# A change to a kernel

A Trainium2 kernel in raw Bass. Each change is traced through the code before it is run; then its result is given, and at the end why.

## The inputs

From the reference program:

~~~python
D_MODEL = 1024
BATCH = 1
SEQ = 512
DEPTH = 2
N_MIXERS = 2
HEAD_DIM = 64
V_DIM = 2 * HEAD_DIM
N_HEADS = D_MODEL // V_DIM
QK_WIDTH = N_HEADS * 2 * HEAD_DIM
V_WIDTH = N_HEADS * V_DIM
ROT_DIM = HEAD_DIM // 4
ROPE_THETA = 500000.0
Q_BLOCK = 128
CONV_WIDTH = 3
CONV_DIM = D_MODEL
D_FF = 4 * D_MODEL
EPS = 1e-6
N_ATTN = (DEPTH + 1) // 2
N_CONV = DEPTH // 2
N_A_LAYERS = DEPTH // 2
N_B_LAYERS = DEPTH - N_A_LAYERS
DN_ALPHA = (2 * DEPTH) ** 0.25
DN_BETA = (8 * DEPTH) ** -0.25
SSD_EXPAND = 2
SSD_D_INNER = SSD_EXPAND * D_MODEL
SSD_HEAD_DIM = 64
SSD_N_HEADS = SSD_D_INNER // SSD_HEAD_DIM
SSD_N_GROUPS = 8
SSD_HEADS_PER_GROUP = SSD_N_HEADS // SSD_N_GROUPS
SSD_D_STATE = 128
SSD_CONV = 4
SSD_CHUNK = 128
SSD_GN = SSD_N_GROUPS * SSD_D_STATE
SSD_CONV_DIM = SSD_D_INNER + 2 * SSD_GN
SSD_IN_DIM = 2 * SSD_D_INNER + 2 * SSD_GN + SSD_N_HEADS
SSD_DT_MIN = 0.001
SSD_DT_MAX = 0.1
MLA_N_HEADS = D_MODEL // 128
MLA_Q_RANK = 384
MLA_KV_RANK = 256
MLA_NOPE = 128
def setup_inputs(seed=0):
    out = dict(first_inputs(seed))
    for name, value in second_inputs(seed + 1).items():
        if name != "x":
            out[name + "_2"] = value
    return out
def setup_inputs(seed=0):
    import zlib
    import numpy as np
    out = dict(_drawn_inputs(seed))
    spreads = {}
    factors = {'attn_lambda_q2': 8.0,
     'norm_mlp_post': 3.092,
     'ssd_conv_b_2': 8.0,
     'ssd_D_2': 8.0,
     'ssd_norm_g_2': 8.0,
     'kv_norm_g_2': 8.0,
     'kv_up_k_2': 3.083,
     'q_down_proj_2': 2.676,
     'q_norm_g_2': 8.0,
     'q_up_proj_2': 2.731,
     'ffn_conv_b_2': 6.678}
    for name, (base, spread) in spreads.items():
        noise = np.random.default_rng([zlib.crc32(name.encode()), seed]).standard_normal(out[name].shape)
        drawn = base * np.exp(spread * noise) if base else spread * noise
        out[name] = __import__('jax').numpy.asarray(drawn.astype(out[name].dtype))
    for name, factor in factors.items():
        out[name] = (out[name] * factor).astype(out[name].dtype)
    return out
~~~

## The kernel

This version passes the check below. Parts that the changes do not touch are left out, as marked.

~~~python
import math
from contextlib import ExitStack, contextmanager
import numpy as np
import concourse.bass as bass
from concourse import mybir
F32 = mybir.dt.float32
F32R = mybir.dt.float32r
I32 = mybir.dt.int32
ACT = mybir.ActivationFunctionType
ALU = mybir.AluOpType
AX_X = mybir.AxisListType.X
P = 128
T = 512
TB = T // P
# ... lines 15 to 18 left out
SEED = 8
# ... lines 20 to 30 left out
GROUPS = 8
SSD_STATE = 128
SSD_H = 32
HPG = 4
PD = 64
FFN = 2816
FFN_T = FFN // P
FFN_HALVES = (10, 12)
MLA_NOPE, MLA_ROPE = 128, 64
# ... lines 40 to 43 left out
TRI = {0: (0, 0), 1: (1, 0), 2: (2, 0), 3: (1, 384)}
TRI_W = (512, 512, 256)
def vector_columns():
    at, n = {}, 0
# ... lines 48 to 51 left out
        at[name] = n
        n += k
# ... lines 54 to 61 stand in the diff
class Stage:
# ... lines 63 to 72 left out
        self.slot, self.k, self.width, self.source, self.use, self.freed = slot, k, width, source, use, freed
# ... lines 74 to 76 left out
def program(nc, a, out, sections=SECTIONS):
    ctx = ExitStack()
    V, NV = vector_columns()
    C, NC = constant_columns()
    def sb(name, shape, dt=F32):
        return ctx.enter_context(nc.sbuf_tensor(name, shape, dt))
    xT = sb("xT", [P, DT_, T])
    acc = sb("acc", [P, DT_, T])
    stg_offset = -(-nc.sbuf_base // 32) * 32
    stg = sb("stg", [P, RING, SLAB])
    wl = nc.alloc_sbuf_tensor_at("wl", [P, RING, SLAB], F32R, offset=stg_offset)
# ... lines 88 to 99 stand in the diff
    diag = sb("diag", [P, T])
    sm = sb("sm", [P, 64])
    fac = sb("fac", [P, 12])
    ln = sb("ln", [P, 16])
    ps = ctx.enter_context(nc.psum_tensor("ps", [P, 8, T], F32))
# ... lines 105 to 111 stand in the diff
    oss, ovar, orstd = sm[:, 48:52], sm[:, 52:56], sm[:, 56:60]
    subg = sm[:, 60:61]
    gather, gather2 = cb[:, 2, :], cb[:, 1, :]
# ... lines 115 to 117 left out
    def new(name):
        return ctx.enter_context(nc.semaphore(name))
    class s:
# ... lines 121 to 125 left out
        sq_sum = new("sq_sum")
# ... lines 127 to 140 left out
        bank_free = new("bank_free")
        const_in = new("const_in")
# ... lines 143 to 146 left out
        stat_used = new("stat_used")
# ... lines 148 to 155 left out
        acc_done = new("acc_done")
        out_done = new("out_done")
        squared = new("squared")
        hid_hi = new("hid_hi")
        hid_lo = new("hid_lo")
        conv_read = new("conv_read")
# ... lines 162 to 175 left out
        lam_done = new("lam_done")
# ... lines 177 to 182 stand in the diff
        v_hi = new("v_hi")
        v_lo = new("v_lo")
        scores_done = new("scores_done")
# ... lines 186 to 198 left out
        o_norm = new("o_norm")
        ot_done = new("ot_done")
        ot_hi = new("ot_hi")
        ot_lo = new("ot_lo")
# ... lines 203 to 205 left out
        cum_t = new("cum_t")
# ... lines 207 to 218 stand in the diff
        y_sq = new("y_sq")
# ... lines 220 to 225 left out
        sc_conv = new("sc_conv")
        y_copied = new("y_copied")
# ... lines 228 to 232 left out
        bc_hi = new("bc_hi")
# ... lines 234 to 241 stand in the diff
        kvq_norm = new("kvq_norm")
# ... lines 243 to 245 left out
        m_out_lo = new("m_out_lo")
# ... lines 247 to 399 left out
    def product(pe, po, lh, ll, rh, rl, start, stop):
        pe.matmul(po, lh, rh, start=start, stop=False)
        pe.matmul(po, lh, rl, start=False, stop=False)
        return pe.matmul(po, ll, rh, start=False, stop=stop)
# ... lines 404 to 651 left out
        ahead, more, sums = 4, 2, False
# ... lines 653 to 693 left out
        def __init__(self, n, width, eps, bank, bank_in=7):
# ... lines 695 to 1086 left out
    class LayerCrossing(Crossing):
        squares = gather2
        def __init__(self, gain, bias, layer, dense, last=False):
# ... lines 1090 to 1095 left out
        def bank_free(self, pe, half, n):
# ... lines 1097 to 1126 left out
        def high(self, act, half, j):
# ... lines 1128 to 1130 left out
            if self.next:
                act.activation(hh[:, j, cols], acc[:, j, cols], ACT.Identity, bias=b, scale=g).then_inc(s.h_hi, 1)
            act.activation(xT[:, j, cols], acc[:, j, cols], ACT.Identity, bias=b, scale=g).then_inc(s.x_new, 1)
# ... lines 1134 to 1136 left out
        def variance(self, dve, half):
# ... lines 1138 to 1145 left out
            dve.scalar_tensor_tensor(stat4[:, b], ps[:, bank, n0 + 2:n0 + 4], 1.0 / D, shift_sq[:, b], ALU.mult,
                                     ALU.subtract).then_inc(s.cross_var, 1)
# ... lines 1148 to 1157 left out
        def second(self, dve, half, j):
            cols, k = half_columns(half), half * DT_ + j
            m = acc[:, j, cols]
            dve.wait_ge(s.normed, self.n + 2 * k + 1)
# ... lines 1162 to 1169 stand in the diff
    POFF = {0: 0, 1: 128, 2: 384, 3: 768}
    def attended(eng_transpose, src, done):
        for kt in (0, 1, 3, 2):
            bank, off = TRI[kt]
            for b in range(kt, TB):
                end = eng_transpose(ps[:, bank, off + (b - kt) * P:off + (b - kt + 1) * P],
                                    src[:, POFF[b] + kt * P:POFF[b] + (kt + 1) * P], ident)
# ... lines 1177 to 1183 stand in the diff
            self.st, self.h = st, h
# ... lines 1185 to 1209 stand in the diff
        def values(self, pe, h):
            pe.wait_ge(s.at_lo, 3 * h + 3)
            for b in range(TB):
                for kt in range(b + 1):
                    t, off = TRI[kt]
                    w = slice(off + (b - kt) * P, off + (b - kt + 1) * P)
                    k = slice(kt * P, (kt + 1) * P)
                    end = product(pe, ps[:, 4, b * P:(b + 1) * P], bh[:, self.A_ + t, w], bl[:, self.A_ + t, w],
                                  bh[:, self.V_, k], bl[:, self.V_, k], kt == 0, kt == b)
            end.then_inc(s.pv_done, 1)
        def turn(self, pe, h):
            for c in range(2):
                pe.wait_ge(s.raw_done, 3 * h + c + 1)
                pe.matmul(ps[:, 5 + c, :], rot, tmp[:, c, :], start=True, stop=True).then_inc(s.rot_done, 1)
# ... lines 1224 to 1228 left out
        def out_transposed(self, pe, h, v_head):
            pe.wait_ge(s.v_lo, TB * v_head + TB)
            pe.wait_ge(s.o_norm, h + 1)
# ... lines 1232 to 1234 left out
        def tensor(self, pe):
# ... lines 1236 to 1267 left out
            pe.wait_ge(s.ot_lo, SEED + HEADS - 1)
            self.out_transposed(pe, HEADS - 1, HEADS - 1)
        def exps(self, act, h):
            for n, b in enumerate(ORDER):
                act.wait_ge(s.negmax, 4 * h + MAXED[b])
                for c in range(2):
                    bank, off = SCORE[c, b]
                    w = (b + 1) * P
                    act.activation(self.prob[c][:, POFF[b]:POFF[b] + w], ps[:, bank, off:off + w], ACT.Exp,
                                   bias=nm[:, 2 * n + c:2 * n + c + 1], scale=64 ** -0.5,
                                   accum_out=den[:, 2 * n + c:2 * n + c + 1]).then_inc(s.exp_done, 1)
        def raw(self, act, h, c, more=True):
            wait_product(act, self.st, c, h)
            act.activation(tmp[:, c, :], ps[:, 5 + c, :], ACT.Copy).then_inc(s.raw_done, 1)
            if more:
                hi_after(act, self.st, c, h)
        def probs_hi(self, act, h):
            for b in range(3):
                act.wait_ge(s.at_done, 3 * h + b + 1)
                act.activation(bh[:, self.A_ + b, 0:TRI_W[b]], ps[:, b, 0:TRI_W[b]], ACT.Copy).then_inc(s.at_hi, 1)
        def out_squares(self, act, h):
            act.wait_ge(s.pv_done, h + 1)
            for b in range(TB):
                act.activation(tmp[:, 5, b * P:(b + 1) * P], ps[:, 4, b * P:(b + 1) * P], ACT.Square,
# ... lines 1292 to 1298 stand in the diff
            act.wait_ge(s.vt_done, h + 1)
            act.wait_ge(s.cross_rstd, 1)
            for b in range(TB):
                k = slice(b * P, (b + 1) * P)
                act.activation(bh[:, self.V_, k], ps[:, 7, k], ACT.Copy, scale=rstd4[:, b:b + 1]).then_inc(s.v_hi, 1)
        def out_hi(self, act, h):
            act.wait_ge(s.ot_done, h + 1)
            act.activation(tile(bh, h), ps[:, 7, :], ACT.Copy, scale=subg).then_inc(s.ot_hi, 1)
# ... lines 1307 to 1312 stand in the diff
            act.activation(lam2, lam2, ACT.Exp).then_inc(s.lam_exp, 1)
            hi_after(act, self.st, 2, 0)
            self.qk_hi(act, 0)
            self.v_hi(act, 0)
            def body(h, before):
                self.exps(act, h)
# ... lines 1319 to 1325 stand in the diff
                self.qk_hi(act, h + 1)
# ... lines 1327 to 1337 left out
        def softmax(self, dve, h):
            for n, b in enumerate(ORDER):
                for c in range(2):
                    bank, off = SCORE[c, b]
                    dve.wait_ge(s.scores_done, 8 * h + SCORED[b][c])
# ... lines 1343 to 1347 left out
            for n, b in enumerate(ORDER):
                r = slice(POFF[b], POFF[b] + (b + 1) * P)
                i0, i1 = inv[:, 2 * n:2 * n + 1], inv[:, 2 * n + 1:2 * n + 2]
# ... lines 1351 to 1359 left out
        def probs_lo(self, dve, h):
            for b in range(3):
                dve.wait_ge(s.at_hi, 3 * h + b + 1)
                w = slice(0, TRI_W[b])
                dve.tensor_tensor(bl[:, self.A_ + b, w], ps[:, b, w], bh[:, self.A_ + b, w].bitcast(F32),
                                  ALU.subtract).then_inc(s.at_lo, 1)
# ... lines 1366 to 1368 left out
        def rope(self, dve, h, c):
            dve.wait_ge(s.rot_done, 2 * h + c + 1)
            dve.tensor_tensor(tmp[:, 3 + c, :], ps[:, 5 + c, :], self.sin, ALU.mult).then_inc(s.rope_done, 1)
            dve.tensor_tensor(tmp[:, c, :], tmp[:, c, :], self.cos, ALU.mult).then_inc(s.rope_done, 1)
            dve.wait_ge(s.rope_done, 6 * h + 3 * c + 2)
            dve.tensor_tensor(tmp[:, c, :], tmp[:, c, :], tmp[:, 3 + c, :], ALU.add).then_inc(s.rope_done, 1)
        def out_scaled(self, dve, h):
            dve.wait_ge(s.o_rstd, h + 1)
            dve.tensor_tensor(tmp[:, 5, :].rearrange("p (b e) -> p b e", b=TB),
                              ps[:, 4, :].rearrange("p (b e) -> p b e", b=TB),
# ... lines 1379 to 1388 stand in the diff
            dve.wait_ge(s.v_hi, TB * h + TB)
            for b in range(TB):
                k = slice(b * P, (b + 1) * P)
                dve.scalar_tensor_tensor(bl[:, self.V_, k], ps[:, 7, k], rstd4[:, b:b + 1],
                                         bh[:, self.V_, k].bitcast(F32), ALU.mult, ALU.subtract).then_inc(s.v_lo, 1)
        def out_lo(self, dve, h):
            dve.wait_ge(s.ot_hi, h + 1)
            dve.scalar_tensor_tensor(tile(bl, h), ps[:, 7, :], subg, tile(bh, h).bitcast(F32),
                                     ALU.mult, ALU.subtract).then_inc(s.ot_lo, 1)
        def vector(self, dve):
# ... lines 1399 to 1420 left out
            self.out_scaled(dve, HEADS - 1)
# ... lines 1422 to 1428 stand in the diff
                    lo_after(pool, self.st, 2, h + 1)
                pool.wait_ge(s.o_var, h + 1)
                pool.tensor_tensor(orstd, ovar, half4, ALU.pow).then_inc(s.o_rstd, 1)
        def ready(self, pe, k):
            pe.wait_ge(s.ot_lo, SEED + k + 1)
    class ShortConv:
        r, r_squared = cb[:, 0, :], cb[:, 1, :]
# ... lines 1436 to 1451 left out
        ahead, more, sums = 4, 2, True
# ... lines 1453 to 1455 left out
        def scalar(self, act):
            for i in loop(act, 4):
                for u in range(2):
# ... lines 1459 to 1463 left out
                    act.activation(tmp[:, 3 * u + 2, :], tmp[:, 3 * u + 1, :], ACT.Copy,
                                   scale=v("conv_w", 16 + 2 * i + u)).then_inc(s.conv_scaled, 1)
# ... lines 1466 to 1498 left out
    class GatedUp:
# ... lines 1500 to 1506 left out
        ahead, more, sums = 4, 2, False
# ... lines 1508 to 1518 left out
        def scalar(self, act):
            for i in loop(act, self.st.iters):
                for u in range(2):
                    act.wait_ge(s.hid_lo, 2 * i + (self.hid + u - 1))
                    for n in range(2):
                        wait_product(act, self.st, 2 * u + n, i)
                        act.activation(tmp[:, 3 * u + n, :], ps[:, 2 * u + n, :], ACT.Identity,
                                       bias=v("ffn_b", 2 * i + (self.b0 + n * FFN_T + u)),
                                       scale=self.taps(n, 2, i, u)).then_inc(s.ffn_scaled, 1)
# ... lines 1528 to 1553 left out
    class Latents:
        cos, sin = acc[0:64, 6, :], acc[0:64, 7, :]
# ... lines 1556 to 1568 left out
        ahead, more, sums = 4, 2, False
# ... lines 1570 to 1643 left out
    class LatentAttention:
        QN, QR, KN, V_, A_ = 8, 9, 10, 11, 12
        WHERE = {3: (0, 0), 2: (1, 0), 0: (1, 384), 1: (2, 0)}
        SCORED = {3: 1, 2: 3, 0: 3, 1: 4}
        prob = acc[:, 0:3, :].rearrange("p a t -> p (a t)")
        scale = (MLA_NOPE + MLA_ROPE) ** -0.5
# ... lines 1650 to 1666 left out
        def scores(self, pe, h):
            pe.wait_ge(s.m_lo, 3 * h + 3)
            for b in (3, 2, 0, 1):
                bank, off = self.WHERE[b]
# ... lines 1671 to 1680 left out
        def values(self, pe, h):
            pe.wait_ge(s.m_v_lo, h + 1)
            pe.wait_ge(s.m_out_lo, h + SEED)
            for kt in range(TB):
                t, off = TRI[kt]
# ... lines 1686 to 1717 left out
        def exps(self, act, h):
            for n, b in enumerate((3, 2, 0, 1)):
                act.wait_ge(s.m_negmax, 4 * h + MAXED[b])
                bank, off = self.WHERE[b]
                w = (b + 1) * P
                act.activation(self.prob[:, POFF[b]:POFF[b] + w], ps[:, bank, off:off + w], ACT.Exp,
                               bias=nm[:, n:n + 1], scale=self.scale,
# ... lines 1725 to 1769 left out
        def softmax(self, dve, h):
            for n, b in enumerate((3, 2, 0, 1)):
                bank, off = self.WHERE[b]
# ... lines 1773 to 1783 left out
        def low(self, dve, h, n, t, src, rows=P):
# ... lines 1785 to 1796 left out
        def probs_lo(self, dve, h):
            for b in range(3):
                dve.wait_ge(s.m_at_hi, 3 * h + b + 1)
                w = slice(0, TRI_W[b])
                dve.tensor_tensor(bl[:, self.A_ + b, w], ps[:, b, w], bh[:, self.A_ + b, w].bitcast(F32),
                                  ALU.subtract).then_inc(s.m_at_lo, 1)
        def out_lo(self, dve, h):
            dve.wait_ge(s.m_out_hi, h + 1)
            dve.tensor_tensor(tile(bl, h), ps[:, 3, :], tile(bh, h).bitcast(F32), ALU.subtract).then_inc(s.m_out_lo, 1)
# ... lines 1806 to 1829 left out
            lo_stage(pool, self.st)
# ... lines 1831 to 1837 stand in the diff
        def __init__(self, st, ssd):
# ... lines 1839 to 1841 left out
        ahead, more, sums = 4, 1, False
        first = 2
        def head(self, pe):
            return [(self.st.at(0, 0), ps[0:SSD_H, 3, :])] + [(self.ssd.at(n, 0), ps[:, n, :]) for n in range(3)]
# ... lines 1846 to 1857 left out
        def turn(self, pe):
            pe.wait_ge(s.cum_done, 4)
            for r in range(TB):
                row, off = TRI[r]
# ... lines 1862 to 1864 left out
        def scalar(self, act):
            hi_after(act, self.st, 0, 0)
            act.activation(exp_a, v("A_log")[0:SSD_H], ACT.Exp).then_inc(s.dt_exp, 1)
# ... lines 1868 to 1896 left out
        def running(self, dve):
# ... lines 1898 to 1900 left out
            dve.tensor_scalar(e, ps[0:SSD_H, 3, :], exp_a, -1.0, ALU.mult, ALU.mult).then_inc(s.dt_done, 1)
            dve.wait_ge(s.dt_done, self.LINKS + 2)
            for r in range(TB):
                row, off = TRI[r]
                dve.tensor_tensor_scan(xT[0:SSD_H, row, off:off + T - r * P], one[:, r * P:T], e[:, r * P:T],
                                       0.0, ALU.mult, ALU.add).then_inc(s.cum_done, 1)
        def tables(self, dve):
            dve.wait_ge(s.cum_done, 4)
            for p in range(3):
                src = xT[0:SSD_H, p, 0:TRI_W[p]]
                dve.tensor_copy(CUM[p][0:SSD_H], src).then_inc(s.cum_n, 1)
                dve.wait_ge(s.cum_n, 2 * p + 1)
                dve.tensor_tensor(CUM[p][SSD_H:2 * SSD_H], src, CUM[p][0:SSD_H].bitcast(F32),
                                  ALU.subtract).then_inc(s.cum_n, 1)
# ... lines 1915 to 1917 left out
            dve.wait_ge(s.cum_n, 7)
# ... lines 1919 to 1926 stand in the diff
        y = [xT[:, 7, :], tmp[:, 0, :]]
        def __init__(self, st, half, steps, before):
            self.before = before
            self.st, self.g0, self.i0, self.steps = st, GROUPS // 2 * half, half, steps
        def project(self, pe, i, pos):
            j = i + self.g0
            if pos in (1, 2):
                pe.wait_ge(s.z_silu, 2 * j + (SEED + pos - 2))
            else:
                pe.wait_ge(s.sc_conv, 4 * j + (SEED + max(0, pos - 2)))
            multiply(pe, self.st, pos, i - self.i0, ps[:, pos % 3, :], hh, hl, 0)
# ... lines 1938 to 1944 stand in the diff
                end = product(pe, ps[:, 3 + row, off:off + T - r * P], bh[:, self.B_, k], bl[:, self.B_, k],
                              bh[:, self.C_, r * P:T], bl[:, self.C_, r * P:T], True, True)
                if r != 1:
                    end.then_inc(s.cb_done, 1)
        def decays(self, pe, i, k):
# ... lines 1950 to 1976 stand in the diff
            for b in range(TB):
                end = pe.matmul(ps[:, 7, b:b + 1], tmp[:, 5, b * P:(b + 1) * P], ones[:, 0:1],
                                start=p == 0 and b == 0, stop=p == 1, skip_group_check=True)
            end.then_inc(s.y_stat, 1)
        def group_spread(self, pe, i):
            pe.wait_ge(s.y_rstd, i + self.g0 + 1)
            for b in range(TB):
# ... lines 1984 to 1995 left out
        def tensor(self, pe):
# ... lines 1997 to 2000 left out
            def body(i, group, ahead, norm=False):
# ... lines 2002 to 2007 left out
                for k in range(HPG):
                    if group:
# ... lines 2010 to 2012 left out
                    if group and not ahead:
                        fill((2, 2, 1, 1)[k])
# ... lines 2015 to 2021 stand in the diff
                if group and ahead:
                    self.group_sums(pe, i, 1)
            if self.i0 == 0:
# ... lines 2025 to 2034 left out
            body(0, True, True)
            for i in loop(pe, 3, 1):
# ... lines 2037 to 2043 stand in the diff
            self.group_spread(pe, 3)
            fill(DT_)
        def scaled(self, act, i, n):
            j = i + self.g0
            wait_product(act, self.st, n, i - self.i0)
# ... lines 2049 to 2052 left out
            act.activation(tmp[:, 1 + 2 * (n % 2), :], ps[:, n % 3, :], ACT.Identity, bias=self.conv_col(i, n, 4),
                           scale=self.conv_col(i, n, 3)).then_inc(s.sc_scaled, 1)
# ... lines 2055 to 2058 left out
        def gate(self, act, i, n):
            j = i + self.g0
            act.wait_ge(s.sc_conv, 4 * j + (SEED + n + 1))
            t = 1 + 2 * (n % 2)
            act.activation(tmp[:, t + 1, :], tmp[:, t, :], ACT.Tanh).then_inc(s.sc_gate, 1)
        def bc_high(self, act, i, n):
            act.wait_ge(s.sc_silu, 4 * (i + self.g0) + n + 1)
            act.activation(bh[:, self.B_ + n, :], tmp[:, 1 + 2 * n, :], ACT.Copy).then_inc(s.bc_hi, 1)
        def z_gates(self, act, i, n):
# ... lines 2068 to 2103 stand in the diff
            act.wait_ge(s.y_stat, 2 * j + (SEED + p))
            act.activation(tmp[:, 5, :], self.y[p], ACT.Square).then_inc(s.y_sq, 1)
        def y_high(self, act, i):
            for p in range(2):
                act.wait_ge(s.y_norm, 2 * (i + self.g0) + p + 1)
                act.activation(tile(bh, 2 * i + p), self.y[p], ACT.Copy).then_inc(s.y_hi, 1)
        def scalar(self, act):
            def body(i, group, ahead, norm=False):
                if group:
                    self.cb_copy(act, i)
                if ahead:
                    self.scaled(act, i + 1, 0)
                    hi_after(act, self.st, 0, i + 1 - self.i0)
                for k in range(HPG):
                    if group:
# ... lines 2119 to 2125 stand in the diff
                        self.gate(act, i + 1, k)
# ... lines 2127 to 2129 left out
                            self.scaled(act, i + 1, k + 1)
# ... lines 2131 to 2142 stand in the diff
                    self.z_gates(act, i + 1, 1)
                    hi_after(act, self.st, 5, i + 1 - self.i0)
            if self.i0 == 0:
# ... lines 2146 to 2148 left out
                for k in range(HPG):
# ... lines 2150 to 2152 left out
                    if k < 3:
                        self.scaled(act, 0, k + 1)
# ... lines 2155 to 2161 stand in the diff
                for i in loop(act, 4, 1):
                    body(i, True, True, True)
            else:
                body(0, True, True)
                body(1, True, True, True)
# ... lines 2167 to 2178 stand in the diff
                dve.wait_ge(s.cb_copied, 3 * j + 3)
            for n, r in enumerate((0, 1, 3, 2)):
                row, off = TRI[r]
                w = slice(off, off + T - r * P)
# ... lines 2183 to 2195 stand in the diff
            dve.wait_ge(s.sc_scaled, 4 * j + n + 1)
            for d in (1, 2, 3):
                op = dve.scalar_tensor_tensor(y[:, d:T], x[:, 0:T - d], self.conv_col(i, n, 3 - d), y[:, d:T],
                                              ALU.mult, ALU.add)
                op.then_inc(s.sc_conv if d == 3 else s.sc_tap, 1)
# ... lines 2201 to 2207 left out
        def bc_low(self, dve, i, n):
            dve.wait_ge(s.bc_hi, 2 * (i + self.g0) + n + 1)
            dve.tensor_tensor(bl[:, self.B_ + n, :], tmp[:, 1 + 2 * n, :], bh[:, self.B_ + n, :].bitcast(F32),
                              ALU.subtract).then_inc(s.bc_lo, 1)
        def z_silus(self, dve, i, n):
# ... lines 2213 to 2223 stand in the diff
            dve.tensor_copy(self.xs[1], self.x_next).then_inc(s.x_kept, 1)
        def skip_and_gate(self, dve, i, p):
            j = i + self.g0
# ... lines 2227 to 2233 stand in the diff
        def group_var(self, dve, i):
# ... lines 2235 to 2243 left out
        def y_low(self, dve, i):
            j = i + self.g0
            for p in range(2):
                dve.wait_ge(s.y_hi, 2 * j + p + 1)
                dve.tensor_tensor(tile(bl, 2 * i + p), self.y[p], tile(bh, 2 * i + p).bitcast(F32),
# ... lines 2249 to 2256 stand in the diff
                    self.group_norm(dve, i - 1)
                for k in range(HPG):
                    if group:
# ... lines 2260 to 2264 left out
                    if ahead:
# ... lines 2266 to 2268 left out
                        if k < 3:
# ... lines 2270 to 2277 stand in the diff
                if ahead:
                    self.keep_x(dve, i + 1)
                    self.z_silus(dve, i + 1, 1)
            if self.i0 == 0:
# ... lines 2282 to 2289 left out
                    self.taps(dve, 0, k + 1)
# ... lines 2291 to 2297 stand in the diff
            body(0, True, True)
            for i in loop(dve, 3, 1):
                body(i, True, True, True)
            body(3, True, self.i0 == 0, True)
# ... lines 2302 to 2318 left out
    class Start:
        def __init__(self, norm):
            self.norm = norm
        def sync(self, sp):
# ... lines 2323 to 2326 left out
            load_slabs(sp, 0, 1)
            sp.dma_start(vec[:], a["vecs"]).then_inc(s.vec_in, 16)
            x_pair(0)
            x_pair(1)
            load_slabs(sp, 1, 2)
            x_pair(2)
# ... lines 2333 to 2352 stand in the diff
                q, k = (tmp[:, 3, 64 * m:64 * m + 64] for m in (2 * n, 2 * n + 1))
# ... lines 2354 to 2360 left out
            dve.scalar_tensor_tensor(lam, lam2[:, 1:2], -LAMBDA_INIT, lam2[:, 0:1],
                                     ALU.add, ALU.subtract).then_inc(s.lam_done, 1)
# ... lines 2363 to 2373 left out
    class Finish:
        def __init__(self, waits):
            self.waits = waits
        def sync(self, sp):
            for half in range(2):
                cols = half_columns(half)
                for j in range(DT_):
                    self.waits(sp, j, half)
                    sp.dma_start(out[j * P:(j + 1) * P, cols], xT[:, j, cols]).then_inc(s.out_done, 16)
# ... lines 2383 to 2452 left out
    with nc.Block() as block:
        @block.sync
        def _(sp):
            steps[0].sync(sp)
            load_slabs(sp, 3, len(slabs))
# ... lines 2458 to 2464 stand in the diff
                step.gpsimd(pool)
# ... lines 2466 to 2482 left out
def packed_vectors(x):
    at, n = vector_columns()
    rows = np.zeros((n, P), np.float32)
# ... lines 2486 to 2512 left out
def constants():
    at, n = constant_columns()
# ... lines 2515 to 2522 left out
    c[:, at["rot"]:at["rot"] + P] = r
# ... lines 2524 to 2526 left out
        r[j, 32 + j] = 1.0
# ... lines 2528 to 2537 stand in the diff
    cos, sin = np.ones((P, T), np.float32), np.zeros((P, T), np.float32)
    for base in (0, 64):
        for half in range(2):
            cos[base + half * HALF_ROT:base + (half + 1) * HALF_ROT] = np.cos(ang)
# ... lines 2542 to 2551 stand in the diff
    from concourse.bass_utils import run_bass_kernel_spmd
    x = {k: np.asarray(w) for k, w in inputs.items()}
    arrays = {k: np.ascontiguousarray(x[k]) for k in NAMES}
    arrays["xT"] = np.ascontiguousarray(x["x"][0].T)
    arrays["vecs"] = packed_vectors(x)
    arrays["consts"] = constants()
# ... lines 2558 to 2565 left out
~~~

## The check

Each version is built for the chip and then run in the instruction-level simulator with its race detector on. The run must end, and the outputs must be finite and agree with the reference within bounds. A version can fail by a data race, a semaphore race, a deadlock, NaN or inf, wrong values, a read of memory that it has not written, or a refusal by the build. The simulator fills memory that was never written with NaN and refuses most reads of bytes that still belong to an earlier tile.

## Change 1, to the kernel above

~~~diff
--- before.py
+++ after.py
@@ -54,8 +54,8 @@
     return at, n
 def constant_columns():
     at, n = {}, 0
-    for name, k in (("ident", P), ("ones", P), ("rot", P), ("rot2", P), ("mask", P), ("sel", HPG * P),
-                    ("cos", T), ("sin", T), ("gmask", GROUPS)):
+    for name, k in (("ident", P), ("ones", P), ("rot", P), ("rot2", P), ("mask", P), ("sel", SSD_H),
+                    ("cos", T), ("sin", T)):
         at[name] = n
         n += k
     return at, n
@@ -88,12 +88,13 @@
     wh = sb("wh", [P, RING, SLAB], F32R)
     hh = sb("hh", [P, DT_, T], F32R)
     hl = sb("hl", [P, DT_, T], F32R)
+    bf_offset = -(-nc.sbuf_base // 32) * 32 + 10 * 4 * T
     bh = sb("bh", [P, 16, T], F32R)
+    bf = nc.alloc_sbuf_tensor_at("bf", [P, 5, T], F32, offset=bf_offset)
     bl = sb("bl", [P, 16, T], F32R)
     vec = sb("vec", [P, NV])
     con = sb("con", [P, C["mask"]])
-    cr = sb("cr", [P, P + P + HPG * P], F32R)
-    gmask = sb("gmask", [P, GROUPS])
+    cr = sb("cr", [P, P + P + SSD_H], F32R)
     positions = sb("positions", [64, T], I32)
     tmp = sb("tmp", [P, 6, T])
     cb = sb("cb", [P, 3, T])
@@ -105,7 +106,7 @@
     ident, ones = con[:, C["ident"]:C["ident"] + P], con[:, C["ones"]:C["ones"] + P]
     rot, rot2 = con[:, C["rot"]:C["rot"] + P], con[:, C["rot2"]:C["rot2"] + P]
     ident_r, mask_r = cr[:, 0:P], cr[:, P:2 * P]
-    sel = cr[:, 2 * P:].rearrange("p (k m) -> p k m", k=HPG)
+    sel = cr[:, 2 * P:]
     stat4, rstd4, half4 = sm[:, 0:4], sm[:, 4:8], sm[:, 8:12]
     lam = sm[:, 12:13]
     mx, nm, den, inv = sm[:, 16:24], sm[:, 24:32], sm[:, 32:40], sm[:, 40:48]
@@ -177,6 +178,7 @@
         raw_done = new("raw_done")
         rot_done = new("rot_done")
         rope_done = new("rope_done")
+        q_zero = new("q_zero")
         qk_hi = new("qk_hi")
         qk_lo = new("qk_lo")
         vt_done = new("vt_done")
@@ -207,12 +209,9 @@
         cum_n = new("cum_n")
         cb_done = new("cb_done")
         cb_copied = new("cb_copied")
-        g_sel = new("g_sel")
         decay_done = new("decay_done")
         e_done = new("e_done")
         w_done = new("w_done")
-        w_hi = new("w_hi")
-        w_lo = new("w_lo")
         y_done = new("y_done")
         y_skip = new("y_skip")
         y_gate = new("y_gate")
@@ -234,8 +233,7 @@
         bc_lo = new("bc_lo")
         x_nat = new("x_nat")
         x_kept = new("x_kept")
-        x_hi = new("x_hi")
-        x_lo = new("x_lo")
+        x_copied = new("x_copied")
         z_gate = new("z_gate")
         z_silu = new("z_silu")
         kvq_copied = new("kvq_copied")
@@ -1162,8 +1160,7 @@
             dve.tensor_tensor(m, m, ps[:, self.bank[half, DT_ - 1], half_columns(1 - half)],
                               ALU.subtract).then_inc(s.normed, 1)
     ORDER = (3, 2, 0, 1)
-    SCORED = {3: (1, 2), 2: (8, 8), 0: (8, 8), 1: (8, 8)}
-    SCORE_PAIRS = (((0, 3), (1, 3)), ((0, 2), (1, 2)), ((0, 1), (1, 0)), ((1, 1), (0, 0)))
+    SCORED = {3: (1, 2), 2: (6, 6), 0: (6, 6), 1: (8, 8)}
     MAXED = {3: 1, 2: 3, 0: 3, 1: 4}
     SCORE = {(c, 3): (c, 0) for c in range(2)} | {(c, 2): (2 + c, 0) for c in range(2)}
     SCORE |= {(c, 0): (2 + c, 384) for c in range(2)} | {(c, 1): (4, 256 * c) for c in range(2)}
@@ -1177,7 +1174,8 @@
             if kt != 1:
                 end.then_inc(done, 1)
     class DiffAttention:
-        V_, Q_, K_, A_ = 8, 9, 10, 11
+        V_, K_, A_ = 8, 10, 11
+        Q_ = (9, 14)
         cos, sin = cb[:, 0, :], cb[:, 1, :]
         prob = [acc[:, 2:5, :].rearrange("p a t -> p (a t)"), acc[:, 5:8, :].rearrange("p a t -> p (a t)")]
         def __init__(self, st, h):
@@ -1185,25 +1183,20 @@
         def project(self, pe, h, c):
             multiply(pe, self.st, c, h, ps[:, 5 + c, :], hh, hl, 0)
         def scores(self, pe, h):
-            pe.wait_ge(s.qk_lo, 2 * h + 2)
-            for n, pair in enumerate(SCORE_PAIRS):
-                if n == 2 and h > 0:
-                    pe.wait_ge(s.o_norm, h)
-                if n == 3:
-                    pe.wait_ge(s.scores_done, 8 * h + 5)
-                for q, k in ((bh, bh), (bh, bl), (bl, bh)):
-                    for c, b in pair:
-                        bank, off = SCORE[c, b]
-                        rows = slice(64 * c, 64 * c + 64)
-                        pe.matmul(ps[:, bank, off:off + (b + 1) * P], q[rows, self.Q_, b * P:(b + 1) * P],
-                                  k[rows, self.K_, 0:(b + 1) * P], start=q is bh and k is bh, stop=False,
-                                  skip_group_check=True)
-                if n == 0:
-                    continue
-                for c, b in (SCORE_PAIRS[0] if n == 1 else ()) + pair:
+            pe.wait_ge(s.qk_lo, 3 * h + 3)
+            if h == 0:
+                pe.wait_ge(s.q_zero, 4)
+            for b in ORDER:
+                for c in range(2):
                     bank, off = SCORE[c, b]
-                    pe.matmul(ps[:, bank, off + b * P:off + (b + 1) * P], ident_r, mask_r, start=False, stop=True,
-                              skip_group_check=True).then_inc(s.scores_done, 1)
+                    n, q0 = (b + 1) * P, b * P
+                    if (c, b) == (0, 1) and h > 0:
+                        pe.wait_ge(s.o_norm, h)
+                    product(pe, ps[:, bank, off:off + n],
+                            bh[:, self.Q_[c], q0:q0 + P], bl[:, self.Q_[c], q0:q0 + P],
+                            bh[:, self.K_, 0:n], bl[:, self.K_, 0:n], True, False)
+                    pe.matmul(ps[:, bank, off + n - P:off + n], ident_r, mask_r,
+                              start=False, stop=True).then_inc(s.scores_done, 1)
         def probs_turned(self, pe, h):
             pe.wait_ge(s.combined, 4 * h + 4)
             attended(pe.transpose, self.prob[0], s.at_done)
@@ -1292,7 +1285,9 @@
                                accum_out=oss[:, b:b + 1]).then_inc(s.o_sq, 1)
         def qk_hi(self, act, h):
             act.wait_ge(s.rope_done, 6 * h + 3)
-            act.activation(bh[:, self.Q_, :], tmp[:, 0, :], ACT.Copy).then_inc(s.qk_hi, 1)
+            for c in range(2):
+                rows = slice(64 * c, 64 * c + 64)
+                act.activation(bh[rows, self.Q_[c], :], tmp[rows, 0, :], ACT.Copy).then_inc(s.qk_hi, 1)
             act.wait_ge(s.rope_done, 6 * h + 6)
             act.activation(bh[:, self.K_, :], tmp[:, 1, :], ACT.Copy).then_inc(s.qk_hi, 1)
         def v_hi(self, act, h):
@@ -1307,6 +1302,10 @@
         def scalar(self, act):
             self.raw(act, 0, 0, False)
             self.raw(act, 0, 1, False)
+            for c in range(2):
+                other = slice(64 - 64 * c, 128 - 64 * c)
+                act.activation(bh[other, self.Q_[c], :], xT[other, 0, :], ACT.Copy, scale=0.0).then_inc(s.q_zero, 1)
+                act.activation(bl[other, self.Q_[c], :], xT[other, 0, :], ACT.Copy, scale=0.0).then_inc(s.q_zero, 1)
             split.hi(act, 5)
             self.raw(act, 0, 2, False)
             act.wait_ge(s.lam_sum, 4)
@@ -1319,7 +1318,7 @@
                 if before:
                     self.out_hi(act, h - 1)
                 else:
-                    act.wait_ge(s.qk_lo, 2)
+                    act.wait_ge(s.qk_lo, 3)
                 self.raw(act, h + 1, 0)
                 self.raw(act, h + 1, 1)
                 self.probs_hi(act, h)
@@ -1379,10 +1378,12 @@
                               orstd.rearrange("p (b a) -> p b a", a=1).to_broadcast([P, TB, P]),
                               ALU.mult).then_inc(s.o_norm, 1)
         def qk_lo(self, dve, h):
-            dve.wait_ge(s.qk_hi, 2 * h + 1)
-            dve.tensor_tensor(bl[:, self.Q_, :], tmp[:, 0, :], bh[:, self.Q_, :].bitcast(F32),
-                              ALU.subtract).then_inc(s.qk_lo, 1)
-            dve.wait_ge(s.qk_hi, 2 * h + 2)
+            for c in range(2):
+                rows = slice(64 * c, 64 * c + 64)
+                dve.wait_ge(s.qk_hi, 3 * h + c + 1)
+                dve.tensor_tensor(bl[rows, self.Q_[c], :], tmp[rows, 0, :], bh[rows, self.Q_[c], :].bitcast(F32),
+                                  ALU.subtract).then_inc(s.qk_lo, 1)
+            dve.wait_ge(s.qk_hi, 3 * h + 3)
             dve.tensor_tensor(bl[:, self.K_, :], tmp[:, 1, :], bh[:, self.K_, :].bitcast(F32),
                               ALU.subtract).then_inc(s.qk_lo, 1)
         def v_low(self, dve, h):
@@ -1422,7 +1423,7 @@
             self.out_lo(dve, HEADS - 1)
         def gpsimd(self, pool):
             split.lo(pool, 5)
-            pool.wait_ge(s.qk_lo, 2)
+            pool.wait_ge(s.qk_lo, 3)
             lo_after(pool, self.st, 2, 0)
             for h in loop(pool, HEADS):
                 if h < HEADS - 1:
@@ -1831,7 +1832,6 @@
         def ready(self, pe, k):
             pe.wait_ge(s.m_out_lo, SEED + k + 1)
     CUM = [wh[:, TABLES, 0:T], wh[:, TABLES, T:2 * T], wl[:, TABLES, 256:512]]
-    CUM_G = [bh[:, 15, :], bl[:, 15, :], bh[:, 14, 256:512]]
     neg_cum, dt_nat = stg[:, TABLES, 0:P], stg[:, TABLES, P:2 * P]
     exp_a = sm[0:SSD_H, 63:64]
     class StepSizes:
@@ -1919,8 +1919,9 @@
         def gpsimd(self, pool):
             lo_stage(pool, self.st)
     class Ssd:
-        B_, C_, X_, W_ = 8, 9, 10, 12
-        decay = xT[:, 0:3, :]
+        B_, C_ = 8, 9
+        decay = (xT[:, 0:3, :], bf[:, 2:5, :])
+        x_turned = bf[:, 0:2, :]
         xs = [xT[:, 3, :], xT[:, 4, :]]
         x_next = stg[:, TABLES, T:2 * T]
         zs = [xT[:, 5, :], xT[:, 6, :]]
@@ -1938,7 +1939,7 @@
         def cb_products(self, pe, i):
             j = i + self.g0
             pe.wait_ge(s.bc_lo, 2 * j + 2)
-            pe.wait_ge(s.x_lo, 2 * j + 2)
+            pe.wait_ge(s.x_copied, 2 * j + 2)
             for r in (0, 1, 3, 2):
                 row, off = TRI[r]
                 k = slice(r * P, (r + 1) * P)
@@ -1950,27 +1951,26 @@
             j = i + self.g0
             if k == 0:
                 pe.wait_ge(s.cb_copied, 3 * j + 3)
-                pe.wait_ge(s.g_sel, 3 * j + 3)
             else:
                 pe.wait_ge(s.e_done, 16 * j + 4 * k)
             for r in (0, 1, 3, 2):
                 row, off = TRI[r]
-                pe.matmul(ps[:, 3 + row, off:off + T - r * P], sel[:, k, :], CUM_G[row][:, off:off + T - r * P],
-                          start=True, stop=False)
+                h = HPG * j + k
+                pe.matmul(ps[:, 3 + row, off:off + T - r * P], sel[:, h:h + 1].to_broadcast([P, P]),
+                          CUM[row][:, off:off + T - r * P], start=True, stop=False)
                 end = pe.matmul(ps[:, 3 + row, off:off + P], mask_r, ident_r, start=False, stop=True)
                 if r != 1:
                     end.then_inc(s.decay_done, 1)
-        def outputs(self, pe, i, k):
+        def outputs(self, pe, i, p):
             j = i + self.g0
-            pe.wait_ge(s.w_lo, 12 * j + (3 * k + 3 + SEED))
-            pe.wait_ge(s.y_copied, 4 * j + (k + SEED))
+            pe.wait_ge(s.w_done, 16 * j + (8 * p + 8))
+            pe.wait_ge(s.y_copied, 2 * j + (p + SEED))
             for r in range(TB):
                 row, off = TRI[r]
-                c = (r % 2) * 256 + k * PD
-                x = slice(c, c + PD)
-                w = slice(off, off + T - r * P)
-                end = product(pe, ps[0:PD, 6, r * P:T], bh[:, self.X_ + r // 2, x], bl[:, self.X_ + r // 2, x],
-                              bh[:, self.W_ + row, w], bl[:, self.W_ + row, w], r == 0, r == TB - 1)
+                for h in range(2):
+                    c = (r % 2) * 256 + (2 * p + h) * PD
+                    end = pe.matmul(ps[h * PD:(h + 1) * PD, 6, r * P:T], self.x_turned[:, r // 2, c:c + PD],
+                                    self.decay[h][:, row, off:off + T - r * P], start=r == 0, stop=r == TB - 1)
             end.then_inc(s.y_done, 1)
         def group_sums(self, pe, i, p):
             pe.wait_ge(s.y_sq, 2 * (i + self.g0) + p + 1)
@@ -2015,7 +2015,8 @@
                     if group:
                         if k == 3:
                             self.group_sums(pe, i, 0)
-                        self.outputs(pe, i, k)
+                        if k % 2:
+                            self.outputs(pe, i, k // 2)
                 if ahead:
                     self.turn_x(pe, i + 1)
                     self.project(pe, i + 1, 5)
@@ -2037,7 +2038,7 @@
                 body(i, True, True, True)
             body(3, True, self.i0 == 0, True)
             if self.i0 == 0:
-                pe.wait_ge(s.x_lo, 2 * (self.g0 + 4) + 2)
+                pe.wait_ge(s.x_copied, 2 * (self.g0 + 4) + 2)
                 fill(2)
             else:
                 self.group_sums(pe, 3, 1)
@@ -2068,36 +2069,28 @@
             wait_product(act, self.st, 4 + n, i - self.i0)
             act.wait_ge(s.sc_silu, 4 * (i + self.g0) + 3 + n)
             act.activation(tmp[:, 2 + 2 * n, :], ps[:, 1 + n, :], ACT.Tanh, scale=0.5).then_inc(s.z_gate, 1)
-        def x_high(self, act, i):
+        def x_copy(self, act, i):
             for c in range(2):
                 act.wait_ge(s.x_nat, 2 * (i + self.g0) + c + 1)
-                act.activation(bh[:, self.X_ + c, :], ps[:, 3 + c, :], ACT.Copy).then_inc(s.x_hi, 1)
+                act.activation(self.x_turned[:, c, :], ps[:, 3 + c, :], ACT.Copy).then_inc(s.x_copied, 1)
         def cb_copy(self, act, i):
             for p in range(3):
                 act.wait_ge(s.cb_done, 3 * (i + self.g0) + p + 1)
                 act.activation(cb[:, p, 0:TRI_W[p]], ps[:, 3 + p, 0:TRI_W[p]], ACT.Copy).then_inc(s.cb_copied, 1)
         def head_exps(self, act, i, k):
             j = i + self.g0
-            act.wait_ge(s.w_lo, 12 * j + (3 * k + SEED))
             for n, r in enumerate((0, 1, 3, 2)):
                 row, off = TRI[r]
                 act.wait_ge(s.decay_done, 12 * j + (SEED + 3 * k + (1, 2, 2, 3)[n]))
                 w = slice(off, off + T - r * P)
                 c = 4 * j + (r * SSD_H + k)
                 bias = neg_cum[:, c:c + 1] if isinstance(c, int) else stg[:, TABLES, bass.ds(c, 1)]
-                act.activation(self.decay[:, row, w], ps[:, 3 + row, w], ACT.Exp, bias=bias).then_inc(s.e_done, 1)
-        def w_high(self, act, i, k):
+                act.activation(self.decay[k % 2][:, row, w], ps[:, 3 + row, w], ACT.Exp, bias=bias).then_inc(s.e_done, 1)
+        def y_copy(self, act, i, p):
             j = i + self.g0
-            for p in range(3):
-                act.wait_ge(s.w_done, 16 * j + (4 * k + (1, 3, 4)[p]))
-                act.activation(bh[:, self.W_ + p, 0:TRI_W[p]], self.decay[:, p, 0:TRI_W[p]],
-                               ACT.Copy).then_inc(s.w_hi, 1)
-        def y_copy(self, act, i, k):
-            j = i + self.g0
-            act.wait_ge(s.y_done, 4 * j + k + 1)
+            act.wait_ge(s.y_done, 2 * j + p + 1)
             act.wait_ge(s.y_lo, 2 * j + SEED)
-            r = (k % 2) * PD
-            act.activation(self.y[k // 2][r:r + PD, :], ps[0:PD, 6, :], ACT.Copy).then_inc(s.y_copied, 1)
+            act.activation(self.y[p], ps[:, 6, :], ACT.Copy).then_inc(s.y_copied, 1)
         def y_square(self, act, i, p):
             j = i + self.g0
             act.wait_ge(s.y_gate, 2 * j + p + 1)
@@ -2119,7 +2112,6 @@
                         self.head_exps(act, i, k)
                         if norm and k == 0:
                             self.y_high(act, i - 1)
-                        self.w_high(act, i, k)
                         if k == 3:
                             self.y_square(act, i, 0)
                     if ahead:
@@ -2131,12 +2123,12 @@
                         else:
                             self.z_gates(act, i + 1, 0)
                         hi_after(act, self.st, k + 1, i + 1 - self.i0)
-                    if group:
-                        self.y_copy(act, i, k)
+                    if group and k % 2:
+                        self.y_copy(act, i, k // 2)
                         if k == 1 and not ahead:
                             split.hi(act, self.out.st.first + self.out.st.ring)
                 if ahead:
-                    self.x_high(act, i + 1)
+                    self.x_copy(act, i + 1)
                 if group:
                     self.y_square(act, i, 1)
                 if ahead:
@@ -2155,7 +2147,7 @@
                         hi_after(act, self.st, k + 1, 0)
                 self.z_gates(act, 0, 0)
                 hi_after(act, self.st, 4, 0)
-                self.x_high(act, 0)
+                self.x_copy(act, 0)
                 self.z_gates(act, 0, 1)
                 hi_after(act, self.st, 5, 0)
                 body(0, True, True)
@@ -2167,12 +2159,6 @@
                 body(2, True, True, True)
                 body(3, True, False, True)
             self.y_high(act, 3)
-        def select(self, dve, i):
-            j = i + self.g0
-            dve.wait_ge(s.decay_done, 12 * j + SEED)
-            m = gmask[:, j:j + 1] if isinstance(j, int) else gmask[:, bass.ds(j, 1)]
-            for p in range(3):
-                dve.tensor_scalar(CUM_G[p], CUM[p].bitcast(F32), m, None, ALU.mult).then_inc(s.g_sel, 1)
         def weights(self, dve, i, k):
             j = i + self.g0
             if k == 0:
@@ -2183,13 +2169,8 @@
                 c = 4 * j + (r * SSD_H + k)
                 dt = dt_nat[:, c:c + 1] if isinstance(c, int) else stg[:, TABLES, bass.ds(c + P, 1)]
                 dve.wait_ge(s.e_done, 16 * j + 4 * k + n + 1)
-                dve.scalar_tensor_tensor(self.decay[:, row, w], self.decay[:, row, w], dt, cb[:, row, w],
-                                         ALU.mult, ALU.mult).then_inc(s.w_done, 1)
-            for p in range(3):
-                dve.wait_ge(s.w_hi, 12 * j + 3 * k + p + 1)
-                w = slice(0, TRI_W[p])
-                dve.tensor_tensor(bl[:, self.W_ + p, w], self.decay[:, p, w], bh[:, self.W_ + p, w].bitcast(F32),
-                                  ALU.subtract).then_inc(s.w_lo, 1)
+                e = self.decay[k % 2][:, row, w]
+                dve.scalar_tensor_tensor(e, e, dt, cb[:, row, w], ALU.mult, ALU.mult).then_inc(s.w_done, 1)
         def taps(self, dve, i, n):
             j = i + self.g0
             x, y = ps[:, n % 3, :], tmp[:, 1 + 2 * (n % 2), :]
@@ -2213,11 +2194,6 @@
             dve.wait_ge(s.z_gate, 2 * (i + self.g0) + n + 1)
             dve.scalar_tensor_tensor(self.zs[n], tmp[:, 2 + 2 * n, :], 1.0, ps[:, 1 + n, :],
                                      ALU.add, ALU.mult).then_inc(s.z_silu, 1)
-        def x_low(self, dve, i):
-            for c in range(2):
-                dve.wait_ge(s.x_hi, 2 * (i + self.g0) + c + 1)
-                dve.tensor_tensor(bl[:, self.X_ + c, :], ps[:, 3 + c, :], bh[:, self.X_ + c, :].bitcast(F32),
-                                  ALU.subtract).then_inc(s.x_lo, 1)
         def keep_x(self, dve, i):
             j = i + self.g0
             dve.wait_ge(s.sc_silu, 4 * j + 4)
@@ -2227,7 +2203,7 @@
             y = self.y[p]
             if p == 1:
                 dve.wait_ge(s.x_kept, j + 1)
-            dve.wait_ge(s.y_copied, 4 * j + (SEED + 2 * p + 2))
+            dve.wait_ge(s.y_copied, 2 * j + (SEED + p + 1))
             dve.scalar_tensor_tensor(y, self.xs[p], v("ssd_D", 2 * j + p), y, ALU.mult, ALU.add).then_inc(s.y_skip, 1)
             dve.wait_ge(s.y_skip, 2 * j + p + 1)
             dve.scalar_tensor_tensor(y, y, 0.5, self.zs[p], ALU.mult, ALU.mult).then_inc(s.y_gate, 1)
@@ -2249,8 +2225,6 @@
                                   ALU.subtract).then_inc(s.y_lo, 1)
         def vector(self, dve):
             def body(i, group, ahead, norm=False):
-                if group:
-                    self.select(dve, i)
                 if ahead:
                     self.taps(dve, i + 1, 0)
                 if norm:
@@ -2270,8 +2244,6 @@
                             self.taps(dve, i + 1, k + 1)
                         else:
                             self.z_silus(dve, i + 1, 0)
-                if ahead:
-                    self.x_low(dve, i + 1)
                 if group:
                     self.skip_and_gate(dve, i, 1)
                     self.group_var(dve, i)
@@ -2291,7 +2263,6 @@
                 self.silu(dve, 0, 3)
                 self.z_silus(dve, 0, 0)
                 self.steps.tables(dve)
-                self.x_low(dve, 0)
                 self.steps.negative(dve)
                 self.keep_x(dve, 0)
                 self.z_silus(dve, 0, 1)
@@ -2333,20 +2304,19 @@
             x_pair(3)
             load_slabs(sp, 2, 3)
             sp.dma_start(con[:], a["consts"][:, 0:C["mask"]]).then_inc(s.const_in, 16)
-            sp.dma_start(acc[:, 0:2, :].rearrange("p a t -> p (a t)")[:, 0:P + HPG * P],
+            sp.dma_start(acc[:, 0:2, :].rearrange("p a t -> p (a t)")[:, 0:P + SSD_H],
                          a["consts"][:, C["mask"]:C["cos"]]).then_inc(s.const_in, 16)
             sp.dma_start(cb[:, 0:2, :].rearrange("p a t -> p (a t)"),
                          a["consts"][:, C["cos"]:C["cos"] + 2 * T]).then_inc(s.const_in, 16)
-            sp.dma_start(gmask[:], a["consts"][:, C["gmask"]:C["gmask"] + GROUPS]).then_inc(s.const_in, 16)
             for n, x in enumerate(("attn_lambda_q1", "attn_lambda_k1", "attn_lambda_q2", "attn_lambda_k2")):
                 sp.dma_start(tmp[:, 3, 64 * n:64 * n + 64], a[x].to_broadcast([P, 64])).then_inc(s.const_in, 16)
             sp.dma_start(positions[:], a["positions_2"].to_broadcast([64, T])).then_inc(s.const_in, 16)
         def vector(self, dve):
             dve.memset(half4, -0.5)
             self.norm.vector(dve)
-            dve.wait_ge(s.const_in, 9 * 16)
+            dve.wait_ge(s.const_in, 8 * 16)
             dve.tensor_copy(ident_r, ident).then_inc(s.const_r, 1)
-            dve.tensor_copy(cr[:, P:], acc[:, 0:2, :].rearrange("p a t -> p (a t)")[:, 0:P + HPG * P])\
+            dve.tensor_copy(cr[:, P:], acc[:, 0:2, :].rearrange("p a t -> p (a t)")[:, 0:P + SSD_H])\
                 .then_inc(s.const_r, 1)
             self.norm.variance(dve)
             for n in range(2):
@@ -2458,7 +2428,7 @@
             steps[-1].sync(sp)
         @block.gpsimd
         def _(pool):
-            for sem in (s.sq_sum, s.bank_free, s.conv_read, s.acc_done, s.stat_used, s.squared, s.ot_lo, s.m_out_lo, s.sc_conv, s.z_silu, s.w_lo, s.decay_done,
+            for sem in (s.sq_sum, s.bank_free, s.conv_read, s.acc_done, s.stat_used, s.squared, s.ot_lo, s.m_out_lo, s.sc_conv, s.z_silu, s.decay_done,
                         s.y_copied, s.y_lo, s.y_stat, s.c_copied, s.conv_u, s.gated):
                 pool.sem_inc(sem, SEED)
             for step in steps[:-1]:
@@ -2528,10 +2498,8 @@
     c[:, at["rot2"]:at["rot2"] + P] = r
     q, k = np.meshgrid(np.arange(P), np.arange(P), indexing="ij")
     c[:, at["mask"]:at["mask"] + P] = np.where(k > q, NEG, 0.0)
-    for h in range(HPG):
-        for row in range(64):
-            if row % HPG == h:
-                c[row, at["sel"] + h * P:at["sel"] + (h + 1) * P] = 1.0
+    for row in range(2 * SSD_H):
+        c[row, at["sel"] + row % SSD_H] = 1.0
     pos = np.arange(T, dtype=np.float32)
     inv = (np.float32(500000.0) ** (-np.arange(0, 2 * HALF_ROT, 2, dtype=np.float32) / (2 * HALF_ROT))).astype(np.float32)
     ang = (pos[None, :] * inv[:, None]).astype(np.float32)
@@ -2542,10 +2510,6 @@
             sin[base + half * HALF_ROT:base + (half + 1) * HALF_ROT] = np.sin(ang)
     c[:, at["cos"]:at["cos"] + T] = cos
     c[:, at["sin"]:at["sin"] + T] = sin
-    for g in range(GROUPS):
-        for row in range(64):
-            if (row % SSD_H) // HPG == g:
-                c[row, at["gmask"] + g] = 1.0
     return c
 def kernel(**inputs):
     from concourse import bacc
~~~

### Trace

1. Hunks in order.
- Constants: `sel` shrinks to 32 columns; `gmask` goes.
- Buffers: `bf` is an F32 view at `bh` + 10 tiles, five tiles long.
- Semaphores: `q_zero` and `x_copied` are new; `g_sel`, `w_hi`, `w_lo`, `x_hi`, `x_lo` go.
- Scores: `SCORED` changes, `Q_ = (9, 14)`, full-height products, zeroed other halves, three `qk_hi`/`qk_lo` per head.
- Ssd: two decay buffers, unsplit `x_turned`, PE reads `CUM` directly, `outputs` and `y_copy` per pair in bank 6, `select`, `x_low`, `w_high` removed.
- Start: `const_in` is 8*16. The seed list loses `w_lo`. `constants()` follows.

2. Constants. DMAs on `const_in`: con, mask/sel, cos/sin, four lambdas and positions make 8, matching `8 * 16`. The slice `C["mask"]:C["cos"]` is 128 + 32 = `P + SSD_H` columns. Rows 0..63 put a one in column `row % 32`, so column h selects `CUM` rows h and h+32, the high and low parts. The values are right.

3. `bf`. A tile is 4*512 = 2048 bytes, so `10 * 4 * T` starts at bh tile 10 and the view ends with tile 14. `x_turned` is tiles 10-11, `decay[1]` is 12-14. B and C are 8-9, and y writes `2*i+p` = 0..7. There is no overlap. The unpadded-growth question does not arise: the view is inside `bh` and `cr` shrinks.

4. Scores. Can a DVE read meet a PE write in one bank? Emission is (0,3),(1,3),(0,2),(1,2),(0,0),(1,0),(0,1),(1,1), counts 1..8. Bank 2 takes counts 3 and 5, bank 3 takes 4 and 6; the softmax waits 6 for both b=2 and b=0. Bank 4 takes 7 and 8 and waits 8. Bank 0 is finished at 1, bank 1 at 2. The `start=True` of (0,0) clears bits of bank 2 after the (0,2) group has ended, and only bits. The previous head's bank 4 reader is closed by `pe.wait_ge(s.o_norm, h)`. Closed.

5. Zero halves. `Q_[0]` rows 64-127 and `Q_[1]` rows 0-63 in bh and bl are written by four ACT copies with scale 0.0, and PE waits `q_zero` 4. Tiles 9 and 14 are outside V 8, K 10, A 11-13 and outputs 0-7, so the zeros last through all heads. Counts: head h ends at 3h+3; `qk_lo` waits 3h+c+1 and 3h+3; PE waits 3h+3; ACT and pool wait 3 for head 0. The contraction adds only zeros. xT holds the loaded input, which is finite. Closed.

6. `outputs`. Trip j=0, p=0: wait `w_done` 8, produced by k=0 and k=1 (4 each); `y_copied` 8, the seed. p=1: 16 and 9. j=7, p=1: `w_done` 128 and `y_copied` 23 = 8+15. `y_copy` waits `y_done` 2j+p+1, and the skip waits 2j+p+9. All match. Outputs lie at partitions 0-63 and 64-127 of bank 6. Does one head's `start` clear the other? The Trainium skill's PSUM page makes the zero region bank × written quadrants, and these quadrants are disjoint. Each head starts at r=0 over all 512 columns.

7. Decay reuse. `head_exps` k=2 overwrites `decay[0]`, read by outputs(0). ACT runs `y_copy(0)` at k=1, which waits `y_done`, before k=2. The k=0 exps of the next group follow `y_copy(1)`, and so does `x_copy(i+1)`. `cb` is rewritten after `cb_done`, which follows outputs(1) and its `w_done` wait. Closed.

8. New read of `CUM` in `decays`. Lifetime end: neg_cum in the same stage slot is needed by `head_exps` until the last k, which follows the last decays, so the slot is already held that long. Start of life is the other side. Writers are DVE: `tables` writes `CUM[p]`, `negative` fills `neg_cum`, ending with `dve.wait_ge(s.cum_n, 7)`. The removed waits carried this: `select(0)` ran on DVE after both, and `pe.wait_ge(s.g_sel, 3 * j + 3)` ordered PE after it; ACT received it through `decay_done`.

9. What orders the first group now? DVE startup: silu(0,3), z_silus(0,0), tables, negative, keep_x, z_silus(0,1). PE `cb_products(0)` waits `bc_lo` 2 and `x_copied` 2. `x_copied` comes from ACT after `x_nat`, a PE transposition of the silu result. The old `x_lo` came from DVE after `tables`, so that link is gone too. `decays(0,0)` then waits `cb_copied` 3, from ACT `cb_copy`, which waits only `cb_done`. No printed link passes through a DVE signal later than tables.

10. Does a projection wait rescue it? For i+1 = 1: pos 0 waits `sc_conv` 12 and pos 1 waits `z_silu` 9, satisfied by z_silus(0,0), which precedes tables. Pos 2 waits `z_silu` 10, which does follow negative, but its consumer `scaled(act, 1, 2)` comes at k=1, after `head_exps(0,0)`. ACT's own earlier steps, `z_gates(0,1)` and `scaled(1,0)`, wait in their printed lines on products and `sc_silu`. Some lines of the PE prologue (2025-2034), `turn_x`, `bc_lo`'s place in the DVE prologue and `scaled` are left out; a `cum_n` wait there would close the gap. None is printed, and the diff adds none.

11. What the gap touches: PE reads `CUM` against DVE writes; ACT reads `neg_cum` against DVE `negative`; ACT also writes `decay[0]` = xT[:, 0:3], whose rows 0-31 are the scans that `tables` reads. The engines are independent queues, so only semaphores order these. On printed lines it is a data race.

12. Operand form. `sel[:, h:h + 1]` takes h = 4j+k from a loop value on PE, while other places use `bass.ds` for a non-int index. Whether a plain slice of a loop value builds is not settled by the printed lines; it stays a lesser risk. A step-0 stationary of 128 columns stays within dim 0 for partitions. The Trainium skill does not say anything against it.

13. Weighing. Attention, counts, aliasing and PSUM groups close. The open fault is the lost edge from DVE `tables` and `negative` to PE `decays(0,0)` and ACT `head_exps(0,0)`, which used to ride on `g_sel`. The race detector should report it first unless a left-out wait covers it; the dynamic slice ranks behind. The forecast is a data race, with a real share left for an unseen wait.

Verdict before the run: it fails with a data race (chance of passing: 45 in 100).

### Result

The version failed with a data race.

~~~text
PsumBankConflict: PSUM bank conflict (core 0): PE WRITE(ps) and the earlier DVE READ(ps) both use PSUM bank 2, partitions 0-31, and nothing orders them: the earlier instruction is DVE instruction #1218 and engine PE is only synchronized with DVE instructions through #1216.
Prior Instruction I-8347 : DVE TensorScalarPtr wait:S[z_gate]>=16 out=[dt.float32@xT_set+3072:[[4096, 128], [1, 512]]] in=[dt.float32@tmp_set+2048:[[3072, 128], [1, 512]], 1, dt.float32@ps_set+1024:[[4096, 128], [1, 512]]] op0=AluOpType.add reverse0=False op1=AluOpType.mult reverse1=False apply_transpose=False is_tensor_scalar_addr=False is_scalar_tensor_tensor=True is_tensor_tensor_scan=False negate_second_output=False  update:S[z_silu]++1
Current Instruction I-18871 :  PE Matmult out=[dt.float32@ps_set+1024:[[4096, 128], [1, 512]]] in=[dt.float32r@bh_set:[[8192, 128], [1, 512]], dt.float32r@wh_set+4096:[[6144, 128], [1, 128]]] start_tensor_calc=True stop_tensor_calc=False tile_size=(128, 128) tile_position=(0, 0) 
~~~

## Trying a fix

The earlier instruction is DVE #1218. Its wait, `z_gate` >= 16, fits `2 * (i + self.g0) + n + 1` only for group j = 7, n = 1, so it is `z_silus` reading `ps[:, 2, :]`. PE then writes bank 2 from bh tile 0, likely a left-out `fill` in the last body, while it has followed DVE only to #1216. `group_var` of group 6, which reaches PE through `y_rstd`, comes before `keep_x` and this read on DVE. Formerly `select` ran on DVE after it, and `decays` waited for `g_sel` 24. The change dropped that wait with the selection; `w_done` in `outputs` comes too late. PE needs a DVE signal after `z_silus(j, 1)`. Placed in `decays` at k = 0, it restores every group, and also the order after `tables` and `negative` in group 0.

~~~diff
--- before.py
+++ after.py
@@ -1952,4 +1952,5 @@
             if k == 0:
                 pe.wait_ge(s.cb_copied, 3 * j + 3)
+                pe.wait_ge(s.z_silu, 2 * j + (SEED + 2))
             else:
                 pe.wait_ge(s.e_done, 16 * j + 4 * k)
~~~

`z_silu` starts at 8 and gains two per group, so group 7 waits for 24, exactly the count after the named read; group 0 waits for 10. All later increments follow on DVE in order. The old `g_sel` wait stood at the same place and required a later DVE instruction, so no new cycle should arise. The remaining risk is a second fault after this point, such as the reuse of `bf` or of the `CUM` slot, or values outside the bounds. Chance of passing: 85 in 100.

The patched version passed the check.

The run confirms that the lost order was the fault the check met; the patched version was not run on a chip. It cures that, with more order than needed: the failing run had passed groups 0 to 6 unreported, so "restores every group" covers waits not shown necessary. The same wait placed before `fill` under `group and not ahead` should also order this pair (not run). "a left-out `fill`": that call is printed, its definition is left out, so which call made the reported write is inferred from its operands.

## Why change 1 failed

The Trainium skill's PSUM page gives the rule: two engines must be kept apart by bank and quadrant. Overlapping accesses raise `PSUM_COLLISION`, and colliding reads return wrong data; a write landing first replaces the input. Before the change `g_sel` protected the read. The last `z_silu` wait in `project`, 14 + 8 = 22, covers groups 0 to 6, and `cb_copied` comes from ACT. The result on a chip could be wrong (not run).

The trace in hindsight. The outcome came by a wrong cause. Steps 8 to 11 saw the lost `g_sel` edge, but followed it only to `CUM`, `neg_cum` and `decay[0]` in group 0.

Step 11's "On printed lines it is a data race" points at the wrong pair: the failing run went past group 0 without a report, so left-out lines likely order it. Step 13's "The open fault is the lost edge" places the fault in that first group, while the reported read belongs to group 7.

Step 10 counted waits 12, 9 and 10 correctly but took only the first trip; at j = 7 the last is 22, two short of the 24 needed. The pass of the patched version also settles step 12's slice doubt for the builder.

To carry over. When a change removes a wait, list everything earlier on the signalling engine that the wait also ordered, including PSUM reads of unrelated banks, and trace not only the first trip but also any trip that takes another path, such as the last one, where the next stage starts using those banks.
